# A change to a kernel

A Trainium2 kernel in raw Bass. Each change is traced through the code before it is run; then its result is given, and at the end why.

## The inputs

From the reference program:

~~~python
D_MODEL = 2048
BATCH = 1
SEQ = 256
DEPTH = 1
DEC_BATCH = 8
DEC_SEQ = 8
PAST_LEN = 256
PAGE_SIZE = 128
HEAD_DIM = 128
NSA_HEADS = 8
NSA_KV_HEADS = 2
NSA_GROUP = NSA_HEADS // NSA_KV_HEADS
CMP_LEN = 32
CMP_STRIDE = 16
SEL_BLOCK = 64
SEL_TOP_N = 16
WINDOW = 512
FORCE_BONUS = 1.0e4
MOBA_HEADS = 4
MOBA_BLOCK = 256
MOBA_TOP_K = 3
MEM_HEADS = 4
N_MEM = 256
NSA_Q_BLOCK = 64
MOBA_Q_BLOCK = 32
NSA_WIDTH = NSA_HEADS * HEAD_DIM
NSA_KV_WIDTH = NSA_KV_HEADS * HEAD_DIM
MOBA_WIDTH = MOBA_HEADS * HEAD_DIM
MEM_WIDTH = MEM_HEADS * HEAD_DIM
N_BRANCH = 3
IN_SPLITS = (NSA_WIDTH, 2 * NSA_KV_WIDTH, 2 * NSA_KV_WIDTH, 2 * NSA_KV_WIDTH, 3 * NSA_HEADS, NSA_WIDTH,
             MOBA_WIDTH, 2 * MOBA_WIDTH, MOBA_WIDTH, MEM_WIDTH, MEM_WIDTH, N_BRANCH * D_MODEL)
IN_WIDTH = sum(IN_SPLITS)
RMS_EPS = 1e-6
NEG_INF = -1e30
kernel_name = 'hybrid_nsa_moba_memory_step'
_drawn_inputs = setup_inputs
def setup_inputs(seed: int = 0) -> dict:
    key = jax.random.key(seed)
    ks = jax.random.split(key, 24)
    f32 = jnp.float32
    n_pages = PAST_LEN // PAGE_SIZE
    n_pool = (5 * DEC_BATCH * n_pages + 3) // 4
    win_rows = min(WINDOW, PAST_LEN)
    def nrm(k, shape, scale):
        return jax.random.normal(k, shape, f32) * scale
    page_table = jax.random.permutation(ks[0], n_pool)[:DEC_BATCH * n_pages].reshape(DEC_BATCH, n_pages).astype(jnp.int32)
    return {
        'x_prompt': nrm(ks[1], (BATCH, SEQ, D_MODEL), 1.0),
        'x_sample': nrm(ks[2], (DEC_BATCH, DEC_SEQ, D_MODEL), 1.0),
        'cache_cmp_kv': nrm(ks[3], (DEPTH, n_pool, PAGE_SIZE, 2, NSA_KV_HEADS, HEAD_DIM), 1.0),
        'cache_sel_kv': nrm(ks[4], (DEPTH, n_pool, PAGE_SIZE, 2, NSA_KV_HEADS, HEAD_DIM), 1.0),
        'cache_moba_kv': nrm(ks[5], (DEPTH, n_pool, PAGE_SIZE, 2, MOBA_HEADS, HEAD_DIM), 1.0),
        'cache_win_kv': nrm(ks[6], (DEPTH, DEC_BATCH, win_rows, 2, NSA_KV_HEADS, HEAD_DIM), 1.0),
        'cache_mem_kv': nrm(ks[7], (DEPTH, DEC_BATCH, N_MEM, 2, MEM_HEADS, HEAD_DIM), 1.0),
        'page_table': page_table,
        'mem_prompt': nrm(ks[8], (BATCH, N_MEM, D_MODEL), 1.0),
        'norm_g': 1.0 + nrm(ks[9], (DEPTH, D_MODEL), 0.1),
        'w_in': nrm(ks[10], (DEPTH, D_MODEL, IN_WIDTH), D_MODEL ** -0.5),
        'phi_pos': nrm(ks[11], (DEPTH, 2, CMP_LEN, HEAD_DIM), 0.1),
        'phi_w1': nrm(ks[12], (DEPTH, 2, CMP_LEN, HEAD_DIM, HEAD_DIM), (CMP_LEN * HEAD_DIM) ** -0.5),
        'phi_w2': nrm(ks[13], (DEPTH, 2, HEAD_DIM, HEAD_DIM), HEAD_DIM ** -0.5),
        'mem_norm_g': 1.0 + nrm(ks[14], (DEPTH, D_MODEL), 0.1),
        'w_mem_kv': nrm(ks[15], (DEPTH, D_MODEL, 2 * MEM_WIDTH), D_MODEL ** -0.5),
        'w_br_nsa': nrm(ks[16], (DEPTH, NSA_WIDTH, D_MODEL), NSA_WIDTH ** -0.5),
        'w_br_moba': nrm(ks[17], (DEPTH, MOBA_WIDTH, D_MODEL), MOBA_WIDTH ** -0.5),
        'w_br_mem': nrm(ks[18], (DEPTH, MEM_WIDTH, D_MODEL), MEM_WIDTH ** -0.5),
        'w_out': nrm(ks[19], (DEPTH, D_MODEL, D_MODEL), D_MODEL ** -0.5),
        'final_norm_g': 1.0 + nrm(ks[20], (D_MODEL,), 0.1),
    }
def setup_inputs(seed=0):
    import zlib
    import numpy as np
    out = dict(_drawn_inputs(seed))
    spreads = {}
    factors = {'phi_pos': 5.805}
    for name, (base, spread) in spreads.items():
        noise = np.random.default_rng([zlib.crc32(name.encode()), seed]).standard_normal(out[name].shape)
        drawn = base * np.exp(spread * noise) if base else spread * noise
        out[name] = jnp.asarray(drawn.astype(out[name].dtype))
    for name, factor in factors.items():
        out[name] = (out[name] * factor).astype(out[name].dtype)
    return out
~~~

## The kernel

This version passes the check below. Parts that the changes do not touch are left out, as marked.

~~~python
import numpy as np
import concourse.bass as bass
from concourse import mybir
from contextlib import ExitStack
P = 128
D_MODEL, SEQ, DEC_BATCH, DEC_SEQ, PAST, PAGE = 2048, 256, 8, 8, 256, 128
HD, NSA_H, GROUPS, MOBA_H, MEM_H, N_MEM = 128, 8, 2, 4, 4, 256
REP = NSA_H // GROUPS
CMP_LEN, CMP_STRIDE = 32, 16
N_CMP = SEQ // CMP_STRIDE - 1
EPS = 1e-6
NEG = -1e30
KB = D_MODEL // P
N_SMP = DEC_BATCH * DEC_SEQ
TOK = SEQ + N_SMP
HEADS = NSA_H + MOBA_H + MEM_H
PAGES = PAST // PAGE
KEYS_S = PAST + DEC_SEQ
SEQS = DEC_BATCH + 1
# ... lines 20 to 23 left out
J_K, J_MEM, J_CMP, J_Q, J_PHI, J_V, J_Z, J_G0, J_MRG, J_OUT, J_END = 0, 4, 8, 10, 16, 20, 24, 32, 40, 64, 72
NGP = 32
# ... lines 26 to 31 left out
class Chain:
# ... lines 33 to 40 left out
    def add(self, ins):
# ... lines 42 to 46 left out
    def link(self, ins):
        self.wait(self.add(ins))
    def settle(self):
        self.n, self.at = self.n + self.at, 0
def build(nc, A):
    ctx = ExitStack()
    with ctx:
# ... lines 54 to 63 left out
        def fixed(name, shape, dt=f32):
            t = at(name, shape, dt, top[0])
            top[0] += -(-4 * int(np.prod(shape[1:])) // 32) * 32
            return t
        raw = fixed("raw", [P, 2, KB, P])
        w_hi = fixed("w_hi", [P, 2, KB, P], f32r)
        w_lo = fixed("w_lo", [P, 2, KB, P], f32r)
        h_hi = fixed("h_hi", [P, KB, TOK], f32r)
        h_lo = fixed("h_lo", [P, KB, TOK], f32r)
        ident = fixed("ident", [P, P])
# ... lines 74 to 76 left out
        dist = fixed("dist", [P, 2 * SEQ])
        mask_cmp = fixed("mask_cmp", [P, 2, CMP_STRIDE])
# ... lines 79 to 91 left out
        kc = fixed("kc", [P, SEQS * GROUPS, N_CMP])
# ... lines 93 to 95 left out
        Z_, O_, Q_, K_, V_, G_ = F, F + 20480, F + 40960, F + 61440, F + 81920, F + 94208
# ... lines 97 to 105 left out
        q_t = at("q_t", [P, HEADS, TOK], f32, Q_)
        kv_t = at("kv_t", [P, 16, TOK], f32, K_)
# ... lines 108 to 117 left out
        o_t = at("o_t", [P, HEADS, TOK], f32, O_)
# ... lines 119 to 124 left out
        p_sel = fixed("p_sel", [P, 384])
# ... lines 126 to 130 left out
        pt_x = fixed("pt_x", [P, 2, SEQ])
        vc_g = fixed("vc_g", [P, P])
        z_tmp = fixed("z_tmp", [P, TOK])
        p_c = at("p_c", [P, 2, P], f32, Z_ + 15 * 4 * TOK)
# ... lines 135 to 138 left out
        o_rows = fixed("o_rows", [P, 3, P])
# ... lines 140 to 144 left out
        vs_sel = fixed("vs_sel", [P, 2, 2 * P])
        vs_win = fixed("vs_win", [P, 2, 2 * P])
        vs_moba = fixed("vs_moba", [P, 2, 4 * P])
        vs_mem = fixed("vs_mem", [P, 2, 4 * P])
        assert top[0] <= G_
        top[0] = G_
# ... lines 151 to 158 stand in the diff
        vs_new = fixed("vs_new", [P, 8 * P])
        ptb = [fixed(f"ptb{n}", [P, 3, P]) for n in range(2)]
        top[0] = used_up
        oz = fixed("oz", [P, 2, TOK])
        g12 = fixed("g12", [P, 2, 2, TOK])
        assert top[0] <= F
# ... lines 165 to 173 left out
        bank = [ctx.enter_context(nc.psum_tensor(f"bank{n}", [P, 512], f32)) for n in range(8)]
        W, (S0, S1, S2, P0, P1, OB) = bank[:2], bank[2:]
# ... lines 176 to 179 left out
        raw_ready, hi_ready, lo_ready, mm_done, w_free = [two(n) for n in ("raw_ready", "hi_ready", "lo_ready", "mm_done", "w_free")]
# ... lines 181 to 183 left out
        v_hi_rdy, v_lo_rdy = sem("v_hi_rdy"), sem("v_lo_rdy")
        (gains_in, ones_rdy, wg0_rdy, hi1_rdy, lo1_rdy, x_squared, m_squared, x_summed, m_summed, ss_done, rms_v, rms_r, hi_x, lo_x, hi_m, lo_m, gn_in, gn_rdy, gn_done, gn_copied,
         consts_in, g_turned, g_tanh, g_rows, pages_in, cmp_in, pos_in, own_cmp, hid_x, hid_e, hid_rdy, kc_done,
         kc_rdy, v_turned, v_rows_rdy, kv_out, gate_wr, gate_rd, vnew_wr, win_wr) = [sem(n) for n in (
# ... lines 188 to 190 left out
        (s_ready, vc_rdy, max_rdy, exp_done, p_ready, pt_ready, pt_copied, o_ready, o_copied, z_rdy, z_tanh, z_done, g0_rdy,
         smp_saved, pt_win_copied) = [sem(n) for n in ("s_ready vc_rdy max_rdy exp_done p_ready pt_ready pt_copied o_ready "
# ... lines 193 to 205 left out
        def cross_rows(i, q):
            flat = p_x[:].rearrange("p q n -> p (q n)")
# ... lines 208 to 211 left out
        def _(sp):
# ... lines 213 to 237 left out
            sp.wait_ge(mm_done[0], 2)
# ... lines 239 to 244 left out
            for u in range(2):
                sp.wait_ge(mm_done[u], J_MEM + 5)
# ... lines 247 to 253 left out
            sp.wait_ge(lo_ready[1], J_V + 1)
            for n in range(4):
                sp.dma_start(raw[:, 1, 4 * n:4 * n + 4, :].rearrange("p k c -> p (k c)"),
                             A["stream"][2 * J_V + 1, :, 4 * n * P:(4 * n + 4) * P]).then_inc(v_raw_in[n], 16)
# ... lines 258 to 269 left out
            def load_values(b):
# ... lines 271 to 276 left out
                sp.dma_start(vs_new[0:DEC_SEQ, :], vnew_dram[b * DEC_SEQ:(b + 1) * DEC_SEQ, :]).then_inc(vs_in, 16)
            for i in range(NSA_H):
                weight_tile(1, J_Z + i + 1)
                if i == NSA_H - 1:
                    sp.wait_ge(o_ready, NSA_H)
# ... lines 282 to 285 left out
                if i == NSA_H - 2:
                    sp.wait_ge(s_ready, 3 * NSA_H)
                    sp.wait_ge(kv_out, 32)
                    sp.wait_ge(smp_saved, 2)
# ... lines 290 to 310 left out
        def _(pool):
# ... lines 312 to 315 left out
            pool.wait_ge(mm_done[1], 4)
            pool.dma_start(pages[:], A["page_table"]).then_inc(pages_in, 16)
            for dst, name in ((w_phi2, "phi_w2"), (dist, "dist"), (mask_cmp, "mask_cmp"),
                              (vis_cmp, "vis_cmp"), (slopes, "slopes"), (ident, "ident")):
                pool.dma_start(dst[:], A[name]).then_inc(consts_in, 16)
# ... lines 321 to 324 left out
            for k in range(3):
                for h in range(NSA_H):
                    if k == 0:
                        dst = gate_smpc[h * DEC_SEQ:(h + 1) * DEC_SEQ, :]
                    else:
                        r0 = (k - 1) * 64 + h * DEC_SEQ
                        dst = gate_smp[r0:r0 + DEC_SEQ, :]
                    with nc.allow_non_contiguous_dma(reason="few gates"):
                        pool.dma_start(dst, src[k, h]).then_inc(gate_rd, 16)
            for u in range(2):
                pool.wait_ge(mm_done[u], J_MEM + 5)
            pool.dma_start(cmp_t[:, :, 2 * SEQS, :], A["phi_pos"]).then_inc(pos_in, 16)
            for u in range(2):
                pool.wait_ge(w_free[u], J_CMP + 2 + 1)
            pool.dma_start(A["mem_out"][0:4].rearrange("t p c -> p t c"), kv_t[:, 12:16, 0:N_MEM]).then_inc(kv_out, 16)
            pool.dma_start(A["kv_out"][0:12].rearrange("t p c -> p t c"), kv_t[:, 0:12, :]).then_inc(kv_out, 16)
            for u in range(2):
                pool.wait_ge(w_free[u], J_V + 1)
            nc.gpsimd.tensor_copy(q_smp[:].rearrange("p b h t -> p h b t"), q_t[:, :, SEQ:TOK].rearrange("p h (b t) -> p h b t", t=DEC_SEQ)).then_inc(smp_saved, 1)
            nc.gpsimd.tensor_copy(k_smp[:], kv_t[:, 4:12, SEQ:TOK]).then_inc(smp_saved, 1)
# ... lines 345 to 351 stand in the diff
            pool.wait_ge(s_ready, 3 * NSA_H)
            for b in range(DEC_BATCH):
                if b:
                    pool.wait_ge(bs_ready, 3 * b)
                cols = slice(b * DEC_SEQ, (b + 1) * DEC_SEQ)
                nc.gpsimd.tensor_copy(kt_nsa[:, :, PAST:KEYS_S], k_smp[:, 0:4, cols]).then_inc(b_staged, 1)
                nc.gpsimd.tensor_copy(kt_moba[:, :, PAST:KEYS_S], k_smp[:, 4:8, cols]).then_inc(b_staged, 1)
                nc.gpsimd.tensor_copy(qb_pad[:, :, 0:DEC_SEQ], q_smp[:, b, NSA_H:HEADS, :]).then_inc(b_staged, 1)
                if b == 0:
                    pool.wait_ge(o_ready, NSA_H)
                    nc.gpsimd.memset(vs_new[:], 0.0).then_inc(new_zero, 1)
            for n in range(DEC_BATCH):
                pool.wait_ge(mm_done[1], J_MRG + 2 * n + 2)
                pool.dma_start(A["win_old"][n], A["cache_win"][n]).then_inc(win_wr, 16)
            for u in range(2):
                pool.wait_ge(mm_done[u], J_OUT + 1)
# ... lines 368 to 370 left out
            with pool.Fori(0, KB // 2 - 1) as k:
                for u in range(2):
                    pool.wait_ge(w_free[u], k + (J_OUT + 2))
                    nc.gpsimd.tensor_tensor(y_sq[:, u, :], one(y_t, k * 2 + u), one(y_t, k * 2 + u), ALU.mult).then_inc(y_sums, 1)
                    pool.wait_ge(y_sums, k * 4 + (2 * u + 2))
                    nc.gpsimd.tensor_tensor(y_ss[:], y_ss[:], y_sq[:, u, :], ALU.add).then_inc(y_sums, 1)
            pool.wait_ge(w_free[0], J_END + 1)
            nc.gpsimd.tensor_tensor(y_sq[:, 0, :], y_t[:, KB - 2, :], y_t[:, KB - 2, :], ALU.mult).then_inc(y_sums, 1)
            pool.wait_ge(y_sums, 2 * KB - 2)
            nc.gpsimd.tensor_tensor(y_ss[:], y_ss[:], y_sq[:, 0, :], ALU.add).then_inc(y_sums, 1)
            pool.wait_ge(win_wr, 16 * DEC_BATCH)
            pool.wait_ge(kv_out, 32)
# ... lines 383 to 385 left out
        def _(act):
            def split_hi(u, j):
                act.wait_ge(raw_ready[u], j * 16 + 16)
                act.wait_ge(mm_done[u], j + 1)
                nc.scalar.activation(w_hi[:, u], raw[:, u], ACT.Copy).then_inc(hi_ready[u], 1)
# ... lines 391 to 396 left out
            def high_part(hi, x, gain, n, done):
                for kb in range(4 * n, 4 * n + 4):
                    nc.scalar.activation(hi[:, kb, :], x[:, kb, :], ACT.Identity, scale=gains[:, gain, kb:kb + 1]).then_inc(done, 1)
# ... lines 400 to 407 left out
            for n in range(4):
                act.wait_ge(raw1_in[n], 16)
                nc.scalar.activation(w_hi[:, 1, 4 * n:4 * n + 4], raw[:, 1, 4 * n:4 * n + 4], ACT.Copy).then_inc(hi1_rdy, 1)
# ... lines 411 to 438 left out
            def turned_v(u, n, idx, m, new):
# ... lines 440 to 444 left out
                nc.scalar.activation(v_rows[:, :, bass.ds(idx * P, P)],
                                     tb[:, 0:256].rearrange("p (n d) -> p n d", n=2), ACT.Copy).then_inc(v_rows_rdy, 1)
                if new is None:
                    act.dma_start(A["mem_out"][bass.ds(m + 4, 1)].rearrange("a p c -> p (a c)"), v_tmp[:, u, 0:N_MEM]).then_inc(v_out[u], 16)
                else:
                    act.dma_start(A["kv_out"][bass.ds(m + 12, 1)].rearrange("a p c -> p (a c)"), v_tmp[:, u, :]).then_inc(v_out[u], 16)
# ... lines 451 to 470 left out
            act.wait_ge(mm_done[1], J_V + 1)
            for n in range(4):
                act.wait_ge(v_raw_in[n], 16)
                nc.scalar.activation(w_hi[:, 1, 4 * n:4 * n + 4], raw[:, 1, 4 * n:4 * n + 4], ACT.Copy).then_inc(v_hi_rdy, 1)
            act.sem_inc(hi_ready[1], 1)
            def value_pair(k):
                for u in range(2):
                    split_hi(u, k + (J_V + 1))
                for u in range(2):
                    turned_v(u, k * 2 + (4 + u), k * 2 + u, k * 2 + u, k * 2 + u)
# ... lines 481 to 497 left out
            def sample_exps(b):
# ... lines 499 to 505 left out
                nc.scalar.activation(pb_mem[:], S2[:, 0:N_MEM], ACT.Exp, bias=nmx[:, 3:4], accum_out=sums[:, 3:4]).then_inc(bexp_done, 1)
# ... lines 507 to 516 left out
            for i in range(NSA_H):
                act.wait_ge(pt_ready, i * 3 + 2)
                nc.scalar.activation(pt_ab[:, 1, :], P1[:], ACT.Copy).then_inc(pt_win_copied, 1)
                z_tanh_tile(0, i)
                act.wait_ge(o_ready, i + 1)
                nc.scalar.activation(o_t[:, i, 0:SEQ], OB[:, 0:SEQ], ACT.Copy)
                nc.scalar.activation(o_t[:, i + NSA_H, 0:SEQ], OB[:, SEQ:2 * SEQ], ACT.Copy).then_inc(o_copied, 1)
                if i + 1 < NSA_H:
# ... lines 525 to 528 left out
            def gate0_tile(u, b):
                split_hi(u, b + (J_G0 + 1))
                act.wait_ge(w_free[u], b + (J_G0 + 2))
                nc.scalar.activation(g0_t[:, b * 2 + u, :], g0_t[:, b * 2 + u, :], ACT.Tanh, scale=0.5).then_inc(g0_rdy, 1)
            for b in range(DEC_BATCH):
                gate0_tile(0, b)
# ... lines 535 to 542 stand in the diff
                    act.wait_ge(oz_rdy, h + 1)
                    nc.scalar.activation(oz_hi[:, h, :], oz[:, h % 2, :], ACT.Copy).then_inc(oz_hi_rdy, 1)
            oz_high(0, 4)
            for k in range(KB // 2):
                for br in range(2):
                    for u in range(2):
                        split_hi(u, k * 3 + (J_MRG + br + 1))
                        act.wait_ge(w_free[u], k * 3 + (J_MRG + br + 2))
# ... lines 551 to 553 left out
                for u in range(2):
                    split_hi(u, k * 3 + (J_MRG + 3))
                    act.wait_ge(mrg_rdy, k * 2 + u + 1)
                    nc.scalar.activation(mrg_hi[:, k * 2 + u, :], bt[:, 0, :], ACT.Copy).then_inc(mrg_hi_rdy, 1)
# ... lines 558 to 563 left out
        def _(dve):
            ch = Chain(dve, dve_chain)
            def split_lo(u, j):
                dve.wait_ge(hi_ready[u], j + 1)
                nc.vector.tensor_tensor(w_lo[:, u], raw[:, u], w_hi[:, u].bitcast(f32), ALU.subtract).then_inc(lo_ready[u], 1)
            for u in range(2):
                dve.sem_inc(lo_ready[u], 1)
                dve.sem_inc(w_free[u], 1)
# ... lines 572 to 575 left out
            def root_input(n, total, v_sem):
                nc.vector.tensor_scalar(rt[:, 0, 0:n], total, 1.0 / D_MODEL, EPS, ALU.mult, ALU.add).then_inc(v_sem, 1)
# ... lines 578 to 585 left out
            def low_part(lo, x, hi, gain, n, ready, done):
                for kb in range(4 * n, 4 * n + 4):
                    dve.wait_ge(ready, kb + 1)
                    nc.vector.scalar_tensor_tensor(lo[:, kb, :], x[:, kb, :], gains[:, gain, kb:kb + 1], hi[:, kb, :].bitcast(f32),
                                                   ALU.mult, ALU.subtract).then_inc(done, 1)
            def key_tile(n, bk, j):
                dve.wait_ge(mm_done[n % 2], j + 2)
                nc.vector.tensor_tensor(kv_t[:, 4 + n, :], bk[:, 0:TOK], inv[:], ALU.mult).then_inc(w_free[n % 2], 1)
# ... lines 594 to 600 left out
            def add_quarter(sq, n, squared, summed):
                dve.wait_ge(squared, n + 1)
                nc.vector.tensor_tensor(sq[:, 0:4], sq[:, 0:4], sq[:, 4 * n:4 * n + 4], ALU.add).then_inc(summed, 1)
                dve.wait_ge(summed, n)
            def add_last(sq, total, summed):
                nc.vector.tensor_tensor(sq[:, 0:2], sq[:, 0:2], sq[:, 2:4], ALU.add).then_inc(summed, 1)
                dve.wait_ge(summed, 4)
                nc.vector.tensor_tensor(total, sq[:, 0, :], sq[:, 1, :], ALU.add).then_inc(summed, 1)
# ... lines 609 to 659 left out
            nc.vector.tensor_scalar(gate_rows[:], gate_rows[:], 0.5, 0.5, ALU.mult, ALU.add).then_inc(g_rows, 1)
# ... lines 661 to 664 left out
            for k in range(2):
                for u in range(2):
                    dve.wait_ge(mm_done[u], J_MEM + 2 + k)
                    nc.vector.tensor_tensor(kv_t[:, 12 + 2 * k + u, 0:N_MEM], ((S0, S1), W)[k][u][:, 0:N_MEM], inv_m[:], ALU.mult).then_inc(w_free[u], 1)
                    split_lo(u, J_MEM + 1 + k)
            def value_tile(u, j, m, n, scale):
                dve.wait_ge(mm_done[u], j + 2)
                dve.wait_ge(v_out[u], m * 16 + 16)
                nc.vector.tensor_tensor(v_tmp[:, u, 0:n], W[u][:, 0:n], scale[:, 0:n], ALU.mult).then_inc(w_free[u], 1)
# ... lines 674 to 677 left out
            for k in range(2):
                for u in range(2):
                    dve.wait_ge(mm_done[u], J_CMP + k + 2)
                    ch.link(nc.vector.tensor_tensor(kv_t[:, 2 * k + u, :], W[u][:, 0:TOK], inv[:], ALU.mult))
                    dve.sem_inc(w_free[u], 1)
# ... lines 683 to 687 left out
            def query_tile(u, j, slot):
                dve.wait_ge(mm_done[u], j + 2)
                nc.vector.scalar_tensor_tensor(slot, W[u][:, 0:TOK], SCALE, inv[:], ALU.mult, ALU.mult).then_inc(w_free[u], 1)
# ... lines 691 to 695 left out
            dve.wait_ge(mm_done[1], J_PHI + 1)
            nc.vector.scalar_tensor_tensor(q_t[:, 11, :], W[1][:, 0:TOK], SCALE, inv[:], ALU.mult, ALU.mult).then_inc(w_free[1], 1)
            def hidden_in(c):
                bk = (S0, S1)[c]
                ch.link(nc.vector.tensor_copy(st[:, c:c + 1], bk[:, 289:290]))
                nc.vector.tensor_scalar_add(hx[:, c, 0:270].rearrange("p (q n) -> p q n", n=N_CMP),
                                            bk[:, 1:289].rearrange("p (q n) -> p q n", n=CMP_STRIDE)[:, :, 0:N_CMP],
                                            st[:, c:c + 1]).then_inc(hid_x, 1)
            def hidden_out(c):
                dve.wait_ge(hid_e, c + 1)
                ch.link(nc.vector.tensor_scalar(he[:, c, 0:270], he[:, c, 0:270], 0.5, 0.5, ALU.mult, ALU.add))
                nc.vector.tensor_tensor(hid[:, c, :], hx[:, c, 0:270], he[:, c, 0:270], ALU.mult).then_inc(hid_rdy, 1)
            for k in range(4):
                query_tile(0, J_PHI + k, q_t[:, 12 + k, :])
                dve.wait_ge(mm_done[1], J_PHI + k + 2)
                dve.sem_inc(hi_ready[1], 1)
                dve.sem_inc(lo_ready[1], 1)
                dve.sem_inc(w_free[1], 1)
                if k % 2 == 1:
                    hidden_in(k // 2)
                    hidden_out(k // 2)
            for n in range(4):
                dve.wait_ge(v_hi_rdy, n + 1)
                nc.vector.tensor_tensor(w_lo[:, 1, 4 * n:4 * n + 4], raw[:, 1, 4 * n:4 * n + 4], w_hi[:, 1, 4 * n:4 * n + 4].bitcast(f32),
                                        ALU.subtract).then_inc(v_lo_rdy, 1)
            dve.wait_ge(v_lo_rdy, 4)
# ... lines 722 to 736 stand in the diff
                ch.link(nc.vector.scalar_tensor_tensor(p_win[:], dist[:, 128:512], slope, S1[:, 0:384], ALU.mult, ALU.add))
                nc.vector.reduce_max(nmx[:, 4:5], p_win[:, 0:128], AX, negate=True)
                nc.vector.reduce_max(nmx[:, 5:6], p_win[:, 128:384], AX, negate=True).then_inc(max_rdy, 1)
                if i % REP == 0:
                    nc.vector.tensor_copy(vc_g[0:N_CMP, :], S1[0:N_CMP, 384:512]).then_inc(vc_rdy, 1)
                dve.wait_ge(s_ready, i * 3 + 3)
                if i < MOBA_H:
                    ch.link(nc.vector.scalar_tensor_tensor(p_x[:].rearrange("p q n -> p (q n)")[:, 0:384],
                                                           dist[:, 128:512], slope_x, S2[:, 0:384], ALU.mult, ALU.add))
                    nc.vector.reduce_max(nmx[:, 6:7], cross_rows(i, 0), AX, negate=True)
                    nc.vector.reduce_max(nmx[:, 7:8], cross_rows(i, 1), AX, negate=True).then_inc(max_rdy, 1)
                else:
                    ch.link(nc.vector.scalar_tensor_tensor(p_x[:].rearrange("p q n -> p (q n)"),
                                                           dist[:], slope_x, S2[:],
                                                           ALU.mult, ALU.add))
                    nc.vector.reduce_max(nmx[:, 6:8], p_x[:], AX, negate=True).then_inc(max_rdy, 1)
                dve.wait_ge(exp_done, i * 8 + 6)
                ch.link(nc.vector.reciprocal(rsc[:, 0:6], sums[:, 0:6]))
# ... lines 755 to 760 left out
                scale_p(p_sel[:, 128:384], 3, 1, 1).then_inc(p_ready, 1)
# ... lines 762 to 767 left out
            def sample_softmax(b):
# ... lines 769 to 780 left out
                nc.vector.tensor_copy(vs_new[32:32 + N_CMP, 0:2 * P], S2[32:32 + N_CMP, 256:512]).then_inc(bvc_rdy, 1)
                nc.vector.reduce_max(nmx[:, 3:4], S2[:, 0:N_MEM], AX, negate=True).then_inc(bmax_rdy, 1)
# ... lines 783 to 796 left out
            dve.wait_ge(kv_out, 32)
            dve.wait_ge(hid_rdy, 2)
            nc.vector.memset(vc_g[:], 0.0).then_inc(pc_zero, 1)
            nc.vector.memset(p_c[:], 0.0).then_inc(pc_zero, 1)
            dve.wait_ge(pc_zero, 2)
            prompt_softmax(0)
            for u in range(2):
                value_tile(u, J_V + 3, 5, TOK, inv)
            for u in range(2):
                dve.wait_ge(v_out[u], 16 * 7)
            def z_scaled(u, i):
                dve.wait_ge(mm_done[u], i + (J_Z + 2))
                ch.link(nc.vector.tensor_tensor(z_t[:, i * 2 + u, :], W[u][:, 0:TOK], inv[:], ALU.mult))
                dve.sem_inc(w_free[u], 1)
                dve.sem_inc(z_rdy, 1)
                split_lo(u, i + (J_Z + 1))
            def z_gated(u, i):
                slot = z_t[:, i * 2 + u, :]
                dve.wait_ge(z_tanh, i * 2 + (u + 1))
                nc.vector.scalar_tensor_tensor(slot, z_tmp[:], 1.0, slot, ALU.add, ALU.mult).then_inc(z_done, 1)
            for i in range(NSA_H):
                dve.wait_ge(pt_ready, i * 3 + 1)
                nc.vector.tensor_copy(pt_ab[:, 0, :], P0[:]).then_inc(pt_copied, 1)
                dve.wait_ge(pt_ready, i * 3 + 3)
                cols = 384 if i < MOBA_H else 512
                nc.vector.tensor_copy(pt_x[:].rearrange("p n q -> p (n q)")[:, 0:cols], S2[:, 0:cols]).then_inc(pt_copied, 1)
                z_scaled(0, i)
# ... lines 824 to 830 stand in the diff
                    dve.wait_ge(pb_zero, 2)
                    sample_softmax(0)
                z_gated(0, i)
                z_scaled(1, i)
                z_gated(1, i)
            def gate0_scaled(u, b):
                dve.wait_ge(mm_done[u], b + (J_G0 + 2))
                nc.vector.tensor_tensor(g0_t[:, b * 2 + u, :], W[u][:, 0:TOK], inv[:], ALU.mult).then_inc(w_free[u], 1)
            dve.wait_ge(z_done, HEADS)
            for b in range(DEC_BATCH):
# ... lines 841 to 844 left out
                dve.wait_ge(bpt_ready, b * 3 + 3)
                nc.vector.tensor_copy(ptb_mem[:].rearrange("p n c -> p (n c)"), S2[:, 0:256]).then_inc(bpt_copied, 1)
                gate0_scaled(0, b)
                dve.wait_ge(brow_ready, b + 1)
                nc.vector.tensor_copy(o_rows[:].rearrange("p n c -> p (n c)"), OB[:, 0:384]).then_inc(brow_copied, 1)
# ... lines 850 to 855 stand in the diff
                for h in range(h0, h1, 2):
                    for u in range(2):
                        if h:
                            dve.wait_ge(oz_lo_rdy, h + u - 1)
                        nc.vector.scalar_tensor_tensor(oz[:, u, :], o_t[:, h + u, :], 0.5, z_t[:, h + u, :], ALU.mult,
                                                       ALU.mult).then_inc(oz_rdy, 1)
                    for u in range(2):
                        dve.wait_ge(oz_hi_rdy, h + u + 1)
# ... lines 864 to 870 stand in the diff
                    for u in range(2):
                        dve.wait_ge(mm_done[u], k * 3 + (J_MRG + br + 2))
                        nc.vector.tensor_tensor(g12[:, u, br, :], W[u][:, 0:TOK], inv[:], ALU.mult).then_inc(w_free[u], 1)
                        split_lo(u, k * 3 + (J_MRG + br + 1))
                        if k == 0 and br * 2 + u < 3:
                            oz_split(4 + 4 * (br * 2 + u), 8 + 4 * (br * 2 + u))
                for u in range(2):
                    banks = ((S0, S1, S2), (P0, P1, OB))[u]
                    dve.wait_ge(mm_done[u], k * 3 + (J_MRG + 4))
# ... lines 880 to 882 left out
                    nc.vector.scalar_tensor_tensor(bt[:, 0, :], g0_t[:, k * 2 + u, :], 1.0, banks[0][:, 0:TOK], ALU.add, ALU.mult)
                    ch.link(nc.vector.scalar_tensor_tensor(bt[:, 1, :], g12[:, u, 0, :], 1.0, banks[1][:, 0:TOK], ALU.add, ALU.mult))
                    nc.vector.scalar_tensor_tensor(bt[:, 2, :], g12[:, u, 1, :], 1.0, banks[2][:, 0:TOK], ALU.add,
                                                   ALU.mult).then_inc(w_free[u], 1)
                    ch.link(nc.vector.tensor_tensor(bt[:, 0, :], bt[:, 0, :], bt[:, 1, :], ALU.add))
                    dve.wait_ge(w_free[u], k * 3 + (J_MRG + 4))
                    nc.vector.tensor_tensor(bt[:, 0, :], bt[:, 0, :], bt[:, 2, :], ALU.add).then_inc(mrg_rdy, 1)
# ... lines 890 to 893 left out
            def out_block(u, k):
                dve.wait_ge(mm_done[u], k + (J_OUT + 2))
                nc.vector.scalar_tensor_tensor(one(y_t, k * 2 + u), W[u][:, 0:TOK], 0.5, one(y_t, k * 2 + u), ALU.mult,
                                               ALU.add).then_inc(w_free[u], 1)
# ... lines 898 to 906 left out
            for u in range(2):
                dve.wait_ge(mm_done[u], J_END + 1)
                nc.vector.scalar_tensor_tensor(y_t[:, KB - 2 + u, :], W[u][:, 0:TOK], 0.5, y_t[:, KB - 2 + u, :], ALU.mult,
                                               ALU.add).then_inc(w_free[u], 1)
            dve.wait_ge(w_free[1], J_END + 1)
# ... lines 912 to 914 left out
            nc.vector.tensor_scalar(v, S0[:, 0:3], 1.0 / D_MODEL, EPS, ALU.mult, ALU.add).then_inc(y_v, 1)
# ... lines 916 to 920 left out
            for n in range(3):
                nc.vector.tensor_scalar_mul(y_diag[:, n, :], ident[:], st[:, 3 + n:4 + n]).then_inc(y_turned, 1)
# ... lines 923 to 927 left out
        def _(pe):
            for u in range(2):
                pe.sem_inc(mm_done[u], 1)
            def part(u, j, hi, lo, n, kbs, out=None, first=0, last=KB - 1, spare=False):
                if kbs[0] == 0:
                    pe.wait_ge(lo_ready[u], j + 2)
                    if not spare:
                        pe.wait_ge(w_free[u], j + 1)
                out = W[u] if out is None else out
                for kb in kbs:
                    nc.tensor.matmul(out[:, 0:n], w_hi[:, u, kb, :], hi[:, kb, :], start=(kb == first), stop=False)
                    nc.tensor.matmul(out[:, 0:n], w_hi[:, u, kb, :], lo[:, kb, :], start=False, stop=False)
                    mm = nc.tensor.matmul(out[:, 0:n], w_lo[:, u, kb, :], hi[:, kb, :], start=False, stop=(kb == last))
                if kbs[-1] == KB - 1:
                    mm.then_inc(mm_done[u], 1)
            ALL, PART_A, PART_B, PART_C = range(KB), range(0, 5), range(5, 10), range(10, KB)
# ... lines 944 to 951 left out
            for kb in range(KB):
                if kb % 4 == 0:
                    pe.wait_ge(x_in[kb // 4], 32)
                    pe.wait_ge(wg0_rdy, kb // 4 + 1)
                mm = nc.tensor.matmul(W[0][:, 0:TOK], raw[:, 0, kb, :], x_t[:, kb, :], start=(kb == 0), stop=(kb == KB - 1))
            mm.then_inc(mm_done[0], 1)
# ... lines 958 to 963 left out
            for kb in range(KB):
                if kb % 4 == 0:
                    pe.wait_ge(lo1_rdy, kb // 4 + 1)
                pe.wait_ge(lo_x, kb + 1)
# ... lines 968 to 970 left out
            mm.then_inc(mm_done[1], 1)
# ... lines 972 to 977 left out
            for u in range(2):
                pe.wait_ge(w_free[u], 2)
# ... lines 980 to 988 left out
            for u in range(2):
                pe.wait_ge(w_free[u], 3)
                part(u, J_MEM, m_hi, m_lo, N_MEM, ALL, (S0, S1)[u], spare=True)
            for u in range(2):
                pe.wait_ge(w_free[u], 5)
# ... lines 994 to 996 left out
            with pe.Fori(0, 2) as k:
                for u in range(2):
                    part(u, k + (J_MEM + 2), m_hi, m_lo, N_MEM, ALL)
                for u in range(2):
                    pe.wait_ge(w_free[u], k + (J_MEM + 4))
                    turn_value(u, k * 2 + u, 2)
            for j in range(J_CMP, J_CMP + 2):
                for u in range(2):
                    part(u, j, h_hi, h_lo, TOK, ALL)
            with pe.Fori(0, J_PHI - J_Q) as k:
                for u in range(2):
                    part(u, k + J_Q, h_hi, h_lo, TOK, ALL)
            pe.wait_ge(cmp_in, 16 * PAGES * 2 * DEC_BATCH)
# ... lines 1010 to 1013 left out
            for k in range(4):
                part(0, J_PHI + k, h_hi, h_lo, TOK, ALL)
                c, m = k // 2, k % 2
                out = (S0, S1)[c][:, 1 - m:1 - m + width].rearrange("p (q g n) -> p q g n", g=PAGES, n=PAGE // CMP_STRIDE)
                pe.wait_ge(raw_ready[1], (J_PHI + k) * 16 + 16)
                for s in range(CMP_STRIDE):
                    mm = nc.tensor.matmul(out, raw[:, 1, s, :], blocks[:, c, s], start=(m + s == 0),
                                          stop=(m == 1 and s == CMP_STRIDE - 1), skip_group_check=True)
# ... lines 1022 to 1053 stand in the diff
                mm.then_inc(s_ready, 1)
                c1 = P if i < MOBA_H else SEQ
                if i >= MOBA_H:
                    nc.tensor.matmul(S2[:, 0:P], q_t[:, i + NSA_H, 0:P], kv_t[:, i + 8, P:SEQ], start=True, stop=True)
                nc.tensor.matmul(S2[:, c1 - P:c1], q_t[:, i + NSA_H, 0:P], kv_t[:, i + 8, 0:P], start=True, stop=True)
                nc.tensor.matmul(S2[:, c1:c1 + SEQ], q_t[:, i + NSA_H, P:SEQ], kv_t[:, i + 8, 0:SEQ],
                                 start=True, stop=True).then_inc(s_ready, 1)
            def prompt_turn(i):
                if i == 0:
                    pe.wait_ge(v_rows_rdy, 12 + 2)
                for n, (bk, p) in enumerate(((P0, p_sel), (P1, p_win))):
                    pe.wait_ge(p_ready, i * 3 + (n + 1))
                    nc.tensor.transpose(bk[:, 384:512], p_c[:, n, :], ident[:])
                    for m in range(3):
                        mm = nc.tensor.transpose(bk[:, m * P:(m + 1) * P], p[:, m * P:(m + 1) * P], ident[:])
                    mm.then_inc(pt_ready, 1)
                pe.wait_ge(p_ready, i * 3 + 3)
                if i < MOBA_H:
                    flat = p_x[:].rearrange("p q n -> p (q n)")
                    for m in range(3):
                        mm = nc.tensor.transpose(S2[:, m * P:(m + 1) * P], flat[:, m * P:(m + 1) * P], ident[:])
                else:
                    for kb in range(2):
                        for q in range(2):
                            c0 = P * (kb ^ (1 - q))
                            mm = nc.tensor.transpose(S2[:, kb * SEQ + q * P:kb * SEQ + (q + 1) * P], p_x[:, q, c0:c0 + P], ident[:])
                mm.then_inc(pt_ready, 1)
            def prompt_values(i):
# ... lines 1082 to 1092 left out
                if i < MOBA_H:
                    flat = pt_x[:].rearrange("p n q -> p (n q)")
# ... lines 1095 to 1102 left out
            def sample_scores(b):
# ... lines 1104 to 1113 left out
                for h in range(MOBA_H):
                    mm = nc.tensor.matmul(S1[32 * h:32 * h + 32, 0:KEYS_S], qb_pad[:, h, :], kt_moba[:, h, :], start=True, stop=True)
                mm.then_inc(bs_ready, 1)
                for g in range(GROUPS):
                    h0 = (b * 2 + g) * N_CMP
                    nc.tensor.matmul(S2[32:32 + N_CMP, 256 + g * P:256 + (g + 1) * P], hid[:, 1, h0:h0 + N_CMP], w_phi2[:, 1, :],
                                     start=True, stop=True)
                for h in range(MEM_H):
                    mm = nc.tensor.matmul(S2[32 * h:32 * h + 32, 0:N_MEM], qb_pad[:, MOBA_H + h, :], kt_mem[:, h, :], start=True, stop=True)
                mm.then_inc(bs_ready, 1)
            def sample_turn(b):
                for n, (bk, p) in enumerate(((P0, pb_nsa), (P1, pb_moba), (S2, pb_mem))):
                    pe.wait_ge(bp_ready, b * 3 + (n + 1))
                    for m in range(3 if n < 2 else 2):
                        mm = nc.tensor.transpose(bk[:, m * P:(m + 1) * P], p[:, m * P:(m + 1) * P], ident[:])
                    mm.then_inc(bpt_ready, 1)
            def sample_values(b):
                pe.wait_ge(bpt_copied, b * 3 + 3)
                pe.wait_ge(vs_in, b * 112 + 112)
# ... lines 1133 to 1139 stand in the diff
                        r = slice(32 * n, 32 * n + 32)
                        if m < 2:
                            nc.tensor.matmul(OB[r, 0:P], ptb[0][:, m, r], vs[:, m, n % 2 * P:n % 2 * P + P], start=(m == 0), stop=False)
                        else:
                            nc.tensor.matmul(OB[r, 0:P], ptb[0][:, 2, r], vs_new[:, n * P:(n + 1) * P], start=False, stop=True)
                for m in range(3):
                    for n in range(4):
                        r = slice(32 * n, 32 * n + 32)
                        if m < 2:
                            nc.tensor.matmul(OB[r, P:2 * P], ptb[1][:, m, r], vs_moba[:, m, n * P:(n + 1) * P], start=(m == 0), stop=False)
                        else:
                            nc.tensor.matmul(OB[r, P:2 * P], ptb[1][:, 2, r], vs_new[:, (4 + n) * P:(5 + n) * P], start=False, stop=True)
                for m in range(2):
                    for n in range(4):
                        r = slice(32 * n, 32 * n + 32)
                        mm = nc.tensor.matmul(OB[r, 2 * P:3 * P], ptb_mem[:, m, r], vs_mem[:, m, n * P:(n + 1) * P],
                                              start=(m == 0), stop=(m == 1))
# ... lines 1157 to 1172 stand in the diff
                part(0, i + J_Z, h_hi, h_lo, TOK, PART_B)
                part(0, i + J_Z, h_hi, h_lo, TOK, PART_C)
                prompt_values(i)
# ... lines 1176 to 1182 stand in the diff
                part(0, b + J_G0, h_hi, h_lo, TOK, PART_A)
                sample_turn(b)
                part(0, b + J_G0, h_hi, h_lo, TOK, PART_B)
                part(0, b + J_G0, h_hi, h_lo, TOK, PART_C)
                sample_values(b)
                if b + 1 < DEC_BATCH:
                    sample_scores(b + 1)
                part(1, b + J_G0, h_hi, h_lo, TOK, PART_A)
                sample_columns(b)
                part(1, b + J_G0, h_hi, h_lo, TOK, PART_B)
                part(1, b + J_G0, h_hi, h_lo, TOK, PART_C)
            for k in range(KB // 2):
                for br in range(2):
                    for u in range(2):
                        part(u, k * 3 + (J_MRG + br), h_hi, h_lo, TOK, ALL)
                for u in range(2):
                    banks = ((S0, S1, S2), (P0, P1, OB))[u]
                    j = k * 3 + (J_MRG + 2)
                    for bk, h0, h1 in ((banks[0], 0, 8), (banks[1], 8, 12), (banks[2], 12, 16)):
# ... lines 1202 to 1227 left out
def kernel(**inputs):
# ... lines 1229 to 1252 left out
    dist = np.where(s <= q, s - q, NEG).astype(np.float32)
    dist = np.concatenate([dist[:P, P:], dist[:P, :P], dist[P:]], 1)
    ends = np.arange(N_CMP) * CMP_STRIDE + CMP_LEN - 1
    seen = ends[None, :] <= np.arange(SEQ)[:, None]
    mask_cmp = np.zeros((P, 2, CMP_STRIDE), np.float32)
# ... lines 1258 to 1264 left out
    bias_nsa = np.tile((s_nsa[:, None, None] * d_smp).reshape(64, KEYS_S), (2, 1)).astype(np.float32)
    bias_moba = np.zeros((MOBA_H, 32, KEYS_S), np.float32)
# ... lines 1267 to 1269 left out
    x = np.concatenate([a["x_prompt"].reshape(SEQ, D_MODEL), a["x_sample"].reshape(N_SMP, D_MODEL)], 0)
    w_gn = np.zeros((P, KB, NGP), np.float32)
    w_gn[:, :, :NG] = w_in[:, W_GN:W_GN + NG].reshape(KB, P, NG).transpose(1, 0, 2)
    pos = np.zeros((P, 2, PAST), np.float32)
    pos[:, :, :CMP_LEN] = a["phi_pos"][0].transpose(2, 0, 1)
    host = {
        "w_gn": w_gn, "fold": np.tile(np.eye(NGP, dtype=np.float32), (P // NGP, 1)),
# ... lines 1277 to 1279 left out
        "gains": np.stack([a["norm_g"][0], a["mem_norm_g"][0], a["final_norm_g"]]).reshape(3, KB, P).transpose(2, 0, 1),
        "page_table": a["page_table"].reshape(1, -1),
        "phi_w2": a["phi_w2"][0].transpose(1, 0, 2),
        "phi_pos": pos.reshape(P, 2, PAGES, PAGE // CMP_STRIDE, CMP_STRIDE).swapaxes(3, 4).reshape(P, 2, PAST),
        "cmp_pages": cmp_c.transpose(0, 2, 4, 3, 1).reshape(n_pool, 2, HD, GROUPS, PAGE // CMP_STRIDE, CMP_STRIDE
                                                            ).swapaxes(4, 5).reshape(n_pool, 2, HD, GROUPS, PAGE),
        "sel_k": keys_t(sel_c[:, :, 0]), "sel_v": sel_c[:, :, 1].reshape(n_pool, PAGE, -1),
        "moba_k": keys_t(moba_c[:, :, 0]), "moba_v": moba_c[:, :, 1].reshape(n_pool, PAGE, -1),
        "win_k": keys_t(win_c[:, :, 0]), "win_v": win_c[:, :, 1].reshape(DEC_BATCH, 2, P, -1),
# ... lines 1289 to 1296 stand in the diff
    nc = bacc.Bacc("TRN2", target_bir_lowering=False, num_devices=1)
    A, arrays = {"n_pool": n_pool}, {}
    for name, v in host.items():
        arrays["in_" + name] = np.ascontiguousarray(v)
        A[name] = nc.dram_tensor("in_" + name, v.shape, mybir.dt.from_np(v.dtype), kind="ExternalInput").ap()
    for name, shape in out_shapes.items():
# ... lines 1303 to 1308 left out
    def pick(ks, vs):
        both = np.stack([kv[:, ks], kv[:, vs]], 1)
        return both[:SEQ][None, None], both[SEQ:].reshape(1, DEC_BATCH, DEC_SEQ, 2, -1, HD)
# ... lines 1312 to 1315 left out
    win_all = np.concatenate([res["out_win_old"].reshape(1, DEC_BATCH, PAST, 2, GROUPS, HD), win_s], 2)
# ... lines 1317 to 1319 left out
    return tuple(np.ascontiguousarray(v) for v in out)
~~~

## The check

Each version is built for the chip and then run in the instruction-level simulator with its race detector on. The run must end, and the outputs must be finite and agree with the reference within bounds. A version can fail by a data race, a semaphore race, a deadlock, NaN or inf, wrong values, a read of memory that it has not written, or a refusal by the build. The simulator fills memory that was never written with NaN and refuses most reads of bytes that still belong to an earlier tile.

## Change 1, to the kernel above

~~~diff
--- before.py
+++ after.py
@@ -151,8 +151,7 @@
         bias_nsa = fixed("bias_nsa", [P, KEYS_S])
         bias_moba = fixed("bias_moba", [P, KEYS_S])
         qb_pad = fixed("qb_pad", [P, 8, 32])
-        pick_nsa = fixed("pick_nsa", [P, 64])
-        pick_x = fixed("pick_x", [P, 32])
+        o_win = fixed("o_win", [P, 64])
         ptb_mem = fixed("ptb_mem", [P, 2, P])
         assert top[0] <= G_ + 4608
         top[0] = G_ + 4608
@@ -345,7 +344,7 @@
             pool.wait_ge(v_rows_rdy, 12 + 2)
             pool.dma_start(vnew_dram, v_new[64:P].rearrange("p t d -> p (t d)")).then_inc(vnew_wr, 16)
             pool.wait_ge(vnew_wr, 16)
-            for dst, name in ((bias_nsa, "bias_nsa"), (bias_moba, "bias_moba"), (pick_nsa, "pick_nsa"), (pick_x, "pick_x")):
+            for dst, name in ((bias_nsa, "bias_nsa"), (bias_moba, "bias_moba")):
                 pool.dma_start(dst[:], A[name]).then_inc(bias_in, 16)
             nc.gpsimd.memset(qb_pad[:], 0.0).then_inc(pad_zero, 1)
             pool.wait_ge(pad_zero, 1)
@@ -535,8 +534,9 @@
                 if b + 1 < DEC_BATCH:
                     sample_exps(b + 1)
                 act.wait_ge(bo_ready, b + 1)
-                nc.scalar.activation(o_t[:, :, SEQ + b * DEC_SEQ:SEQ + (b + 1) * DEC_SEQ],
-                                     OB[:, 384:512].rearrange("p (h t) -> p h t", t=DEC_SEQ), ACT.Copy).then_inc(bo_copied, 1)
+                nc.scalar.activation(o_win[:], OB[:, 64:P], ACT.Copy).then_inc(bo_copied, 1)
+                nc.scalar.activation(o_t[:, NSA_H:HEADS, SEQ + b * DEC_SEQ:SEQ + (b + 1) * DEC_SEQ],
+                                     OB[:, P:3 * P].rearrange("p (h t) -> p h t", t=32)[:, :, 0:DEC_SEQ], ACT.Copy).then_inc(bo_copied, 1)
                 gate0_tile(1, b)
             def oz_high(h0, h1):
                 for h in range(h0, h1):
@@ -722,15 +722,20 @@
             dve.sem_inc(lo_ready[1], 1)
             dve.wait_ge(kc_done, 1)
             nc.vector.tensor_copy(kc[:].rearrange("p s n -> p (s n)"), S2[:, 0:270]).then_inc(kc_rdy, 1)
+            dve.wait_ge(kv_out, 32)
+            dve.wait_ge(smp_saved, 2)
+            for g in range(GROUPS):
+                own = S2[:, (2 * DEC_BATCH + g) * N_CMP:(2 * DEC_BATCH + g + 1) * N_CMP]
+                nc.vector.tensor_copy(kv_t[:, 3 + g, TOK - N_CMP:TOK], own)
+                nc.vector.tensor_copy(kv_t[:, 4 + g, SEQ:SEQ + N_CMP], own).then_inc(kc_rdy, 1)
             def prompt_softmax(i):
                 slope = slopes[:, i:i + 1]
                 slope_x = slopes[:, i + NSA_H:i + NSA_H + 1]
                 dve.wait_ge(s_ready, i * 3 + 1)
-                ch.link(nc.vector.tensor_tensor(p_c[:, :, 0:N_CMP],
-                                                S0[:, 384:416].rearrange("p (q n) -> p q n", q=2)[:, :, 0:N_CMP],
-                                                mask_cmp[:, :, 0:N_CMP], ALU.add))
+                nc.vector.tensor_tensor(p_c[:, 0, 0:N_CMP], S0[:, 0:N_CMP], mask_cmp[:, 0, 0:N_CMP], ALU.add)
+                ch.link(nc.vector.tensor_tensor(p_c[:, 1, 0:N_CMP], S0[:, 384 + N_CMP:384 + 2 * N_CMP], mask_cmp[:, 1, 0:N_CMP], ALU.add))
                 nc.vector.reduce_max(nmx[:, 0:2], p_c[:, :, 0:N_CMP], AX, negate=True).then_inc(max_rdy, 1)
-                ch.link(nc.vector.scalar_tensor_tensor(p_sel[:], dist[:, 128:512], slope, S0[:, 0:384], ALU.mult, ALU.add))
+                ch.link(nc.vector.scalar_tensor_tensor(p_sel[:], dist[:, 128:512], slope, S0[:, N_CMP:384 + N_CMP], ALU.mult, ALU.add))
                 nc.vector.reduce_max(nmx[:, 2:3], p_sel[:, 0:128], AX, negate=True)
                 nc.vector.reduce_max(nmx[:, 3:4], p_sel[:, 128:384], AX, negate=True).then_inc(max_rdy, 1)
                 dve.wait_ge(s_ready, i * 3 + 2)
@@ -824,7 +829,7 @@
                 if i + 1 < NSA_H:
                     prompt_softmax(i + 1)
                 else:
-                    dve.wait_ge(bias_in, 64)
+                    dve.wait_ge(bias_in, 32)
                     dve.wait_ge(gate_rd, 24 * 16)
                     nc.vector.memset(pb_nsa[:, KEYS_S:3 * P], 0.0).then_inc(pb_zero, 1)
                     nc.vector.memset(pb_moba[:, KEYS_S:3 * P], 0.0).then_inc(pb_zero, 1)
@@ -850,6 +855,11 @@
                 split_lo(0, b + (J_G0 + 1))
                 if b + 1 < DEC_BATCH:
                     sample_softmax(b + 1)
+                dve.wait_ge(bo_ready, b + 1)
+                dve.wait_ge(bo_copied, 3 * b + 1)
+                nc.vector.tensor_tensor(o_t[:, 0:NSA_H, SEQ + b * DEC_SEQ:SEQ + (b + 1) * DEC_SEQ],
+                                        OB[:, 0:64].rearrange("p (h t) -> p h t", t=DEC_SEQ),
+                                        o_win[:].rearrange("p (h t) -> p h t", t=DEC_SEQ), ALU.add).then_inc(bo_copied, 1)
                 gate0_scaled(1, b)
                 split_lo(1, b + (J_G0 + 1))
             def oz_split(h0, h1):
@@ -864,7 +874,7 @@
                         nc.vector.tensor_tensor(oz_lo[:, h + u, :], oz[:, u, :], oz_hi[:, h + u, :].bitcast(f32),
                                                 ALU.subtract).then_inc(oz_lo_rdy, 1)
             dve.wait_ge(o_copied, NSA_H)
-            dve.wait_ge(bo_copied, DEC_BATCH)
+            dve.wait_ge(bo_copied, 3 * DEC_BATCH)
             oz_split(0, 4)
             for k in range(KB // 2):
                 for br in range(2):
@@ -1022,32 +1032,35 @@
                 mm.then_inc(mm_done[1], 1)
             pe.wait_ge(hid_rdy, 1)
             nc.tensor.matmul(S2[:, 0:270], w_phi2[:, 0, :], hid[:, 0, :], start=True, stop=True).then_inc(kc_done, 1)
-            def value_pair(k):
-                for u in range(2):
-                    if u and isinstance(k, int) and k == 0:
-                        pe.wait_ge(w_free[1], J_V + 1)
-                        for kb in ALL:
-                            if kb % 4 == 0:
-                                pe.wait_ge(v_lo_rdy, kb // 4 + 1)
-                            nc.tensor.matmul(W[1][:, 0:TOK], w_hi[:, 1, kb, :], h_hi[:, kb, :], start=(kb == 0), stop=False)
-                            nc.tensor.matmul(W[1][:, 0:TOK], w_hi[:, 1, kb, :], h_lo[:, kb, :], start=False, stop=False)
-                            mm = nc.tensor.matmul(W[1][:, 0:TOK], w_lo[:, 1, kb, :], h_hi[:, kb, :], start=False, stop=(kb == KB - 1))
-                        mm.then_inc(mm_done[1], 1)
-                    else:
-                        part(u, k + J_V, h_hi, h_lo, TOK, ALL)
+            def turn_pair(k):
                 for u in range(2):
                     pe.wait_ge(w_free[u], k + (J_V + 2))
                     turn_value(u, k * 2 + (u + 4), 3)
+            def first_value_pair():
+                part(0, J_V, h_hi, h_lo, TOK, ALL)
+                pe.wait_ge(w_free[1], J_V + 1)
+                for kb in ALL:
+                    if kb % 4 == 0:
+                        pe.wait_ge(v_lo_rdy, kb // 4 + 1)
+                    nc.tensor.matmul(W[1][:, 0:TOK], w_hi[:, 1, kb, :], h_hi[:, kb, :], start=(kb == 0), stop=False)
+                    nc.tensor.matmul(W[1][:, 0:TOK], w_hi[:, 1, kb, :], h_lo[:, kb, :], start=False, stop=False)
+                    mm = nc.tensor.matmul(W[1][:, 0:TOK], w_lo[:, 1, kb, :], h_hi[:, kb, :], start=False, stop=(kb == KB - 1))
+                mm.then_inc(mm_done[1], 1)
+            def value_pair(k):
+                part(0, k + J_V, h_hi, h_lo, TOK, range(0, 3))
+                turn_pair(k - 1)
+                part(0, k + J_V, h_hi, h_lo, TOK, range(3, KB))
+                part(1, k + J_V, h_hi, h_lo, TOK, ALL)
             def prompt_scores(i):
                 g = i // REP
-                for q in range(2):
-                    nc.tensor.matmul(S0[:, 384 + 16 * q:384 + 16 * q + N_CMP], q_t[:, i, q * P:(q + 1) * P],
-                                     kc[:, 2 * DEC_BATCH + g, :], start=True, stop=True)
-                for bk, tile_k in ((S0, g + 4), (S1, g + 6)):
-                    nc.tensor.matmul(bk[:, 0:128], q_t[:, i, 0:P], kv_t[:, tile_k, 0:P], start=True, stop=True)
-                    mm = nc.tensor.matmul(bk[:, 128:384], q_t[:, i, P:SEQ], kv_t[:, tile_k, 0:SEQ], start=True, stop=True)
-                    if bk is S0:
-                        mm.then_inc(s_ready, 1)
+                flat = kv_t[:].rearrange("p a c -> p (a c)")
+                k0 = (g + 4) * TOK
+                c0 = N_CMP + P
+                nc.tensor.matmul(S0[:, 0:c0], q_t[:, i, 0:P], flat[:, k0 - N_CMP:k0 + P], start=True, stop=True)
+                nc.tensor.matmul(S0[:, c0:c0 + SEQ + N_CMP], q_t[:, i, P:SEQ], flat[:, k0:k0 + SEQ + N_CMP],
+                                 start=True, stop=True).then_inc(s_ready, 1)
+                nc.tensor.matmul(S1[:, 0:128], q_t[:, i, 0:P], kv_t[:, g + 6, 0:P], start=True, stop=True)
+                mm = nc.tensor.matmul(S1[:, 128:384], q_t[:, i, P:SEQ], kv_t[:, g + 6, 0:SEQ], start=True, stop=True)
                 if i % REP == 0:
                     mm = nc.tensor.matmul(S1[0:N_CMP, 384:512], hid[:, 1, (2 * DEC_BATCH + g) * N_CMP:(2 * DEC_BATCH + g + 1) * N_CMP],
                                           w_phi2[:, 1, :], start=True, stop=True)
@@ -1133,7 +1146,7 @@
                 pe.wait_ge(bvc_rdy, b + 1)
                 if b == 0:
                     pe.wait_ge(o_copied, NSA_H)
-                pe.wait_ge(bo_copied, b)
+                pe.wait_ge(bo_copied, 3 * b)
                 for m in range(3):
                     for n in range(4):
                         vs = (vs_sel, vs_win)[n // 2]
@@ -1157,16 +1170,16 @@
                 mm.then_inc(brow_ready, 1)
             def sample_columns(b):
                 pe.wait_ge(brow_copied, b + 1)
-                pe.wait_ge(bo_copied, b)
-                nc.tensor.matmul(OB[:, 384:448], o_rows[:, 0, :], pick_nsa[:], start=True, stop=True)
-                nc.tensor.matmul(OB[:, 448:480], o_rows[:, 1, :], pick_x[:], start=True, stop=True)
-                nc.tensor.matmul(OB[:, 480:512], o_rows[:, 2, :], pick_x[:], start=True, stop=True).then_inc(bo_ready, 1)
-            value_pair(0)
+                for m in range(3):
+                    mm = nc.tensor.transpose(OB[:, m * P:(m + 1) * P], o_rows[:, m, :], ident[:])
+                mm.then_inc(bo_ready, 1)
+            first_value_pair()
             with pe.Fori(1, 3) as k:
                 value_pair(k)
-            pe.wait_ge(kc_rdy, 1)
+            pe.wait_ge(kc_rdy, 3)
             prompt_scores(0)
             value_pair(3)
+            turn_pair(3)
             for i in range(NSA_H):
                 part(0, i + J_Z, h_hi, h_lo, TOK, PART_A)
                 prompt_turn(i)
@@ -1176,7 +1189,7 @@
                 if i + 1 < NSA_H:
                     prompt_scores(i + 1)
                 else:
-                    pe.wait_ge(bias_in, 64)
+                    pe.wait_ge(bias_in, 32)
                     sample_scores(0)
                 part(1, i + J_Z, h_hi, h_lo, TOK, ALL)
             for b in range(DEC_BATCH):
@@ -1289,8 +1302,6 @@
         "mem_k": keys_t(mem_c[:, :, 0]), "mem_v": mem_c[:, :, 1].reshape(DEC_BATCH, 2, P, -1),
         "cache_win": win_c.reshape(DEC_BATCH, PAST, -1),
         "dist": dist, "mask_cmp": mask_cmp, "vis_cmp": vis, "slopes": slopes,
-        "pick_nsa": np.tile(np.eye(64, dtype=np.float32), (2, 1)),
-        "pick_x": np.kron(np.eye(4), np.eye(32, DEC_SEQ)).astype(np.float32),
         "bias_nsa": bias_nsa, "bias_moba": bias_moba.reshape(P, KEYS_S), "ident": np.eye(P, dtype=np.float32),
     }
     out_shapes = {"y_out": (KB, P, TOK), "kv_out": (20, P, TOK), "mem_out": (8, P, N_MEM), "win_old": (DEC_BATCH, PAST, 4 * HD)}
~~~

### Trace

1. Hunks in order.
- SBUF: `pick_nsa`, `pick_x` go and `o_win` [P,64] arrives.
- Pool: two bias DMAs instead of four.
- ACT: OB[:,64:128] goes to `o_win`, OB[:,128:384] to `o_t` heads 8..15, each incrementing `bo_copied`.
- DVE: four copies of own compressed keys into `kv_t`, `kc_rdy` total 3; `prompt_softmax` reads new S0 columns.
- `bias_in` waits become 32.
- DVE: new add into `o_t` heads 0..7; the final `bo_copied` wait is 24.
- PE: value pairs turned one trip later; `prompt_scores` uses a flat `kv_t` view; `sample_values` waits 3b; `sample_columns` is three transposes.
- Host: both pick arrays go.

2. Space. 256+128 bytes leave and 256 enter, before `assert top[0] <= G_ + 4608`; later tensors restart at `G_ + 4608`. The sum shrinks by 128. The old uses of both names (DMA list, `sample_columns`, host) are all removed. `bias_in` receives 2 x 16 = 32, which both waits now ask.

3. Which columns do the new key copies fill? TOK=320, N_CMP=15. g=0: tile 3 columns 305:320 and tile 4 columns 256:271. g=1: tile 4 columns 305:320 and tile 5 columns 256:271. The two writes into tile 4 are disjoint. The source is S2 at (16+g)*15, so 240:255 and 255:270, inside the 270 columns that `kc_done` covers and equal to the old `kc[:, 2 * DEC_BATCH + g, :]`.

4. Does anything still need the overwritten bytes? The `kv_out` DMA reads tiles 0:12, and `dve.wait_ge(kv_out, 32)` covers both DMAs. Sample keys in tiles 4:12 are saved by Pool, covered by `smp_saved` 2. Window and MoBA keys sit in tiles 6..11, untouched. The read of prompt K/V for compression precedes `hid`, which precedes `kc_done`; its exact lines are left out.

5. Can those waits cycle? Pool's copies need `w_free[u] >= J_V + 1` = 21. DVE has made them by the end of the k=3 trip, where tile J_PHI+3 is finished, before the new waits. Pool's `wait_ge(v_rows_rdy, 14)` comes after the copies. Nothing printed in Pool ahead of them needs a later DVE instruction.

6. `kc_rdy`: one from `kc` and one per g, total 3. The uncounted tile 3+g copy precedes the counted one on VectorE's strict FIFO queue. `pe.wait_ge(kc_rdy, 3)` stands before `prompt_scores(0)`, so both the reads of `kv_t` and the reuse of S2 follow.

7. Flat scores. g=0: k0=1280. First matmul: flat 1265:1408 gives S0[0:143], compressed then keys 0:128. Second: flat 1280:1551 gives S0[143:414], keys then compressed at 399:414. DVE reads 0:15, 399:414 and 15:399 (384 wide against `dist[:,128:512]`). g=1: k0=1600, preceding columns are tile 4's 305:320, following ones tile 5's 256:271. Widths 143 and 271 fit a bank, and each group is closed before the next opens. In `p_c` the first half has no link, but the link on the following instruction completes after it, and `reduce_max` comes later.

8. Delayed turns. PE trip k=1: part(0, J_V+1) blocks 0..2, then `turn_pair(0)` waiting `w_free[u] >= 22`, which the value tiles of k=0 supply. The first part needs `lo_ready[0] >= 23`; ACT's `split_hi` for both u comes before `turned_v` in its `value_pair`, so ACT does not wait for the turn first. k=2 gives 23. For k=3, `turn_pair(2)` waits 24, after `prompt_scores(0)`. DVE's tile k waits `v_out` from turn k-1, which PE issues before finishing part(0, k), so that resolves. `v_tmp` is not rewritten before the turn is copied out.

9. Does `prompt_softmax(0)` block that? It waits for `exp_done`, and ACT must first finish `turned_v` of pair 2. PE reaches `turn_pair(2)` after needing split_lo(0, J_V+3). The lines of DVE's value loop are left out, but the passing order puts tiles J_V..J_V+2 and their next-weight splits ahead of the softmax, since only tile J_V+3 is printed after it. `turn_pair(3)` follows, feeding `v_rows_rdy` 14 and the `v_out` 112 wait. The turn bank was already used after `prompt_scores(0)` for pair 3, so scores in S0..S2 leave it alone; the W[0] group is in another bank. The body of `turn_value` is left out.

10. Sample columns. `brow_copied` b+1 protects OB rows, then transposes write OB[:,0:384]. NSA rows are 32n + 8*head + t: columns 0:64 selected (with compressed), 64:128 window; adding them is what the stacked eye did. MoBA and memory rows are 32h+t; `t=32` with `0:DEC_SEQ` gives 8 heads x 8, matching `o_t` 8..15. The DVE add has one PSUM input and one SBUF input, which is legal.

11. `bo_copied`. b=0: ACT adds 2 and DVE 1, 3 in all. `sample_values(1)` waits 3. DVE's wait at b=1 is 4. Could another increment meet it? `bo_ready` 2 follows PE's wait for 3, and ACT's first copy precedes its second in FIFO order, so 4 is the `o_win` copy. b=7: wait 22, end 24, equal to the final wait. `o_win` is rewritten only after `bo_ready` b+2, which needs 3(b+1), DVE's read included.

12. Cycle at b? PE's columns need part(1) PART_A, fed by DVE's previous-trip split_lo(1), and `sample_scores(b+1)` before them. DVE reaches the wait after softmax b+1, whose exponentials ACT makes before its own `bo_ready` wait. PE does not need gate0_scaled(1, b) there. It advances.

13. Does DVE share OB with ACT? DVE starts at 3b+1, while ACT's second activation may still read OB[:,128:384], same bank and quadrants. The Trainium skill's PSUM page says that two different engines reading one bank and quadrant collide on the chip, disjoint columns included. Nothing printed orders the pair. The data are read by both and written by neither, so no value is at stake in an ordinary race test; whether the simulator's detector counts read against read is not shown. This stays open as the main risk. `o_t` heads 0..7 and 8..15 are disjoint.

14. Weighing. Indices, counts and queue orders close. The one possible fault is the ACT/DVE pair of reads of OB, a bank conflict if the detector flags two reads. The riskiest new data access, the flat read across tiles of `kv_t`, is closed by `pe.wait_ge(kc_rdy, 3)`. The forecast is a pass, with the read pair as the reservation.

Verdict before the run: it passes the check (chance of passing: 66 in 100).

### Result

The version failed with a data race.

~~~text
PsumBankConflict: PSUM bank conflict (core 0): DVE READ(bank7) and the earlier Activation READ(bank7) both use PSUM bank 7, partitions 0-31, and nothing orders them: the earlier instruction is Activation instruction #269 and engine DVE is only synchronized with Activation instructions through #268.
Prior Instruction I-2111 : ACT Activation out=[dt.float32@o_t_96_set+2816:[[5120, 128], [320, 8], [1, 8]]] in=[dt.float32@bank7_set+128:[[512, 128], [32, 8], [1, 8]], 0, 1, 0] func=ActivationFunctionType.Copy  update:S[bo_copied]++1
Current Instruction I-3449 : DVE TensorTensor wait:S[bo_copied]>=1 out=[dt.float32@o_t_96_set+256:[[5120, 128], [320, 8], [1, 8]]] in=[dt.float32@bank7_set:[[512, 128], [1, 64]], dt.float32@o_win_124_set:[[64, 128], [1, 64]]] op=AluOpType.add  update:S[bo_copied]++1
~~~

## Trying a fix

Step 13 found it: bank7 is `OB`, I-2111 is ACT's second copy, I-3449 DVE's add. At b = 0 `3 * b + 1` proves only ACT #268, not #269. The wait must also count the second copy's increment, hence `3 * b + 2`.

~~~diff
--- before.py
+++ after.py
@@ -857,5 +857,5 @@
                     sample_softmax(b + 1)
                 dve.wait_ge(bo_ready, b + 1)
-                dve.wait_ge(bo_copied, 3 * b + 1)
+                dve.wait_ge(bo_copied, 3 * b + 2)
                 nc.vector.tensor_tensor(o_t[:, 0:NSA_H, SEQ + b * DEC_SEQ:SEQ + (b + 1) * DEC_SEQ],
                                         OB[:, 0:64].rearrange("p (h t) -> p h t", t=DEC_SEQ),
~~~

Each round starts at 3b; ACT's two copies bring `bo_copied` to 3b + 2 and only then does DVE add and make it 3b + 3. Thus 3b for PE and the final 24 still hold. ACT needs nothing from DVE between its two copies, so no cycle appears, and no space changes. What remains is a fault in rounds 1 to 7, the merge or the values that the stopped run hid; the traced columns and counts make that unlikely. Chance of passing: 91 in 100.

The patched version passed the check.

The run confirms that ordering DVE's add after both ACT copies removes the conflict, and that rounds 1 to 7, the merge and the outputs pass with it; the patched version was not run on a chip. The patch cures the fault. It gives up only the overlap of the add with ACT's second copy, which was the conflict itself. The wait for 3b and the final 24 stand, and the printed code shows no other place to mend.

## Why change 1 failed

The deciding rule is in the message and on the PSUM page of the Trainium skill: two engines may not use one bank and quadrant unordered, two reads of disjoint columns included. On a chip, overlapping reads raise `PSUM_COLLISION`, status 1004, and mostly get wrong data. Before the change one ACT activation drained `OB[:, 384:512]` alone, so no such pair existed here.

The trace in hindsight. Step 13 found the exact pair and the rule, then left the outcome undecided: "whether the simulator's detector counts read against read is not shown. This stays open". The PSUM page it cited lists ScalarE-read with VectorE-read among the colliding pairs, which should have weighed toward a failure.

"no value is at stake in an ordinary race test" asks too little, since the page says that on the chip colliding reads mostly return wrong data.

Step 11 proved that the value 4 at b=1 is the `o_win` copy. It asked whether another increment could meet the wait, but not whether that copy was ACT's last access to `OB` in the round. Step 14 then said "Indices, counts and queue orders close", which is false for the count `3 * b + 1`, and forecast a pass although it named this pair as the one possible fault.

To carry over. When a PSUM bank's drain is split between ScalarE and VectorE, the later engine's access must be ordered, by its own wait or through a chain of waits, after the earlier engine's last access to that bank and quadrant, reads of other columns included, not just after the copy whose data it needs.
